# A change to a kernel

A Trainium2 kernel in Tile. Each change is traced through the code before it is run; then its result is given, and at the end why.

## The inputs

From the reference program:

~~~python
D_MODEL = 1024
BATCH = 1
SEQ = 512
DEPTH = 2
CHUNK = 64
Q_BLOCK = 128
D_FF = 2816
RMS_EPS = 1e-6
NEG_INF = -1e30
DIFF_HEADS = 4
DIFF_QK_DIM = 64
DIFF_V_DIM = 2 * DIFF_QK_DIM
SB_HEADS = 4
SB_HEAD_DIM = 128
DIFF_Q_COLS = DIFF_HEADS * 2 * DIFF_QK_DIM
DIFF_V_COLS = DIFF_HEADS * DIFF_V_DIM
SB_COLS = SB_HEADS * SB_HEAD_DIM
ATT_IN_DIM = 2 * DIFF_Q_COLS + DIFF_V_COLS + 3 * SB_COLS
ATT_MIX_DIM = DIFF_V_COLS + SB_COLS
GDN_HEADS = 8
GDN_HEAD_DIM = 128
GDN_CONV = 4
GDN_MIX_DIM = GDN_HEADS * GDN_HEAD_DIM
GDN_QKV_DIM = 3 * GDN_MIX_DIM
GDN_IN_DIM = GDN_QKV_DIM + GDN_MIX_DIM + 2 * GDN_HEADS
N_EVEN = (DEPTH + 1) // 2
N_ODD = DEPTH // 2
kernel_name = 'hybrid_streaming_diff_sb_gdn'
~~~

The reference program's inputs, by name, type and shape:

~~~text
x: float32 [1, 512, 1024]
ffn1_norm: float32 [2, 1024]
ffn1_w_gate: float32 [2, 1024, 2816]
ffn1_w_up: float32 [2, 1024, 2816]
ffn1_w_down: float32 [2, 2816, 1024]
mix_norm: float32 [2, 1024]
att_w_in: float32 [1, 1024, 3072]
diff_lambda: float32 [1, 4, 64]
diff_subln: float32 [1, 128]
att_w_out: float32 [1, 1024, 1024]
gdn_w_in: float32 [1, 1024, 4112]
gdn_conv_w: float32 [1, 4, 3072]
gdn_a_log: float32 [1, 8]
gdn_dt_bias: float32 [1, 8]
gdn_norm: float32 [1, 128]
gdn_w_out: float32 [1, 1024, 1024]
ffn2_norm: float32 [2, 1024]
ffn2_w_gate: float32 [2, 1024, 2816]
ffn2_w_up: float32 [2, 1024, 2816]
ffn2_w_down: float32 [2, 2816, 1024]
final_norm: float32 [1024]
~~~

## The kernel

This version passes the check below. Parts that the changes do not touch are left out, as marked.

~~~python
import math
from contextlib import ExitStack, nullcontext
import concourse.bass as bass
import concourse.tile as tile
from concourse import mybir
from concourse.hw_specs import get_activation_tables
from concourse.masks import make_identity
from concourse._compat import with_exitstack
F32 = mybir.dt.float32
F32R = mybir.dt.float32r
AF = mybir.ActivationFunctionType
ALU = mybir.AluOpType
P = 128
T = 512
D = 1024
KC = D // P
FF = 2816
NF = FF // P
NB = T // P
EPS = 1e-6
NEG = -1e30
EXP_LN_SET = list(get_activation_tables("trn2")).index("natural_log_exp_and_others")
NRAW, NSPL = 3, 3
BASE = 32
BPITCH = BASE * P + BASE
TPITCH = P // BASE * BPITCH
HPITCH = NB * TPITCH
NBLK = NB * P // BASE
ORDER = (3, 2, 1, 0)
W_DIFF, W_SB = 2, 3
A = (10.5, 3, 23.5, 21.5, 36.5, 54.5, 1.7, 58.5, 4, 66.5, 72.5, 72.5)
B = (1.5, 8.5, 30.5, 2.4, 36.5, 3, 48.5)
C = (1.5, 4.5, 8.5, 3, 36.5, 3, 48.5)
E = (1.5, 4.5, 8.5, 1.1)
def interleave(chains, width):
    chains = list(chains)
    live = []
    while chains or live:
        while chains and len(live) < width:
            live.append(chains.pop(0))
        for c in list(live):
            if next(c, live) is live:
                live.remove(c)
def blend(*streams):
    live = [[first, i, pitch, iter(steps)] for i, (steps, first, pitch) in enumerate(streams)]
    while live:
        s = min(live)
        if next(s[3], live) is live:
            live.remove(s)
        else:
            s[0] += s[2]
def side_by_side(*chains):
    live = list(chains)
    while live:
        live = [c for c in live if next(c, live) is not live]
        yield
def in_turn(*chains):
    for c in chains:
        yield from c
class Ordered:
    def __init__(self, tc):
        self.tc, self.engine = tc, tc.nc.tensor
    def matmul(self, *args, **kw):
        return self.tc.keep_in_program_order(self.engine.matmul(*args, **kw))
    def transpose(self, **kw):
        return self.tc.keep_in_program_order(self.engine.transpose(**kw))
class Trunk:
    def __init__(self, ctx, tc):
        self.tc = tc
        self.nc = tc.nc
        self.const = ctx.enter_context(tc.tile_pool(name="const", bufs=1))
        self.xp = ctx.enter_context(tc.tile_pool(name="xp", bufs=1))
        self.wp = ctx.enter_context(tc.tile_pool(name="wp", bufs=4))
        self.np_ = ctx.enter_context(tc.tile_pool(name="np", bufs=2))
        self.ps = ctx.enter_context(tc.tile_pool(name="ps", bufs=2, space=bass.MemoryType.PSUM))
        self.dram = ctx.enter_context(tc.tile_pool(name="dr", bufs=1, space=bass.MemoryType.DRAM))
        self.ahead, self.pending, self.pin = [], [], None
        self.te = self.nc.tensor
        self.x = [self.xp.tile([P, T], F32, name=f"x{c}") for c in range(KC)]
        self.consts()
    def consts(self):
        nc, c = self.nc, self.const
        self.ident = c.tile([P, P], F32, name="ident")
        make_identity(nc, self.ident)
        self.ones = c.tile([P, P], F32, name="ones")
        nc.vector.memset(self.ones, 1.0)
        self.half = {}
        for e in (-0.5, 0.5):
            self.half[e] = c.tile([P, NB], F32, name=f"half{e > 0}")
            nc.vector.memset(self.half[e], e)
    def mm_ps(self):
        return self.ps.tile([P, T], F32, tag="mm", name="mm")
    def a_ps(self):
        return self.ps.tile([P, T], F32, tag="pa", name="pa", bufs=3)
    def b_ps(self):
        return self.ps.tile([P, T], F32, tag="pb", name="pb", bufs=3)
    def load_cols(self, name, srcs, queue):
        nc = self.nc
        n = sum(s.shape[0] for s in srcs)
        raw = self.np_.tile([P, P], F32, tag="colraw", name="colraw")
# ... lines 101 to 104 left out
        ps = self.a_ps()
        nc.tensor.transpose(out=ps[:, :n], in_=raw[:n, :], identity=self.ident[:n, :n])
        t = self.const.tile([P, n], F32, name=name)
        nc.scalar.copy(out=t, in_=ps[:, :n])
        return t
    def rpow(self, out, in_, n, e=-0.5):
        self.nc.gpsimd.tensor_tensor(out, in_, self.half[e][:, :n], op=ALU.pow)
    def panel(self, src, a, b):
        if self.ahead:
            return self.ahead.pop()
        nc = self.nc
        raw = self.wp.tile([P, 1024], F32, tag="raw", name="raw", bufs=NRAW)
        v = raw[:, :a * b].rearrange("p (a b) -> p a b", b=b)
        nc.sync.dma_start(v, src)
        h = self.wp.tile([P, 1024], F32R, tag="wh", name="wh", bufs=NSPL)
        l = self.wp.tile([P, 1024], F32R, tag="wl", name="wl", bufs=NSPL)
        n = a * b
        nc.scalar.copy(out=h[:, :n], in_=raw[:, :n])
        nc.vector.tensor_tensor(l[:, :n], raw[:, :n], h[:, :n].bitcast(F32), op=ALU.subtract)
        return (h[:, :n].rearrange("p (a b) -> p a b", b=b),
                l[:, :n].rearrange("p (a b) -> p a b", b=b))
    def mm3(self, out, lhs, rhs, start, stop):
        (lh, ll), (rh, rl) = lhs, rhs
        self.te.matmul(out, lhsT=lh, rhs=rh, start=start, stop=False)
        self.te.matmul(out, lhsT=lh, rhs=rl, start=False, stop=False)
        self.te.matmul(out, lhsT=ll, rhs=rh, start=False, stop=stop)
    def exp_ln_tables(self):
        nc = self.nc
        ld = nc.scalar.add_instruction(mybir.InstLoadActFuncSet(
            name=nc.get_next_instruction_name(), act_func_set_id=EXP_LN_SET, ins=[], outs=[]))
        dep = mybir.DependencyInfo(mybir.DependencyClass.NoSync, mybir.DependencyReason.DATA)
        self.tc.add_manual_dep(ld.ins, self.last_act.ins.name, dep, reason="tables")
        return ld, dep
    def fetch_x(self, x, b0, b1):
        for b in range(b0, b1):
            self.last_x = self.nc.sync.dma_start(self.xin[b], x[b * P:(b + 1) * P, :])
    def turn_x(self):
        self.xps = [f() for f in (self.mm_ps, self.mm_ps) + (self.a_ps, self.b_ps) * 3]
        for b in range(NB):
            for c in range(KC):
                self.nc.tensor.transpose(out=self.xps[c][:, b * P:(b + 1) * P],
                                         in_=self.xin[b][:, c * P:(c + 1) * P],
                                         identity=self.ident)
    def ahead_of(self, w):
        self.ahead.append(self.panel(self.rows_half(w, 0, 0), 4, 256))
    def split(self, pool, tagh, tagl, src, gain=None, bufs=None):
        nc = self.nc
        kw = {} if bufs is None else {"bufs": bufs}
        h = pool.tile([P, T], F32R, tag=tagh, name=tagh, **kw)
        l = pool.tile([P, T], F32R, tag=tagl, name=tagl, **kw)
        if gain is None:
            nc.scalar.copy(out=h, in_=src)
            nc.vector.tensor_tensor(l, src, h.bitcast(F32), op=ALU.subtract)
        else:
            nc.scalar.activation(h, src, AF.Copy, scale=gain)
            nc.vector.scalar_tensor_tensor(l, src, gain, h.bitcast(F32), ALU.mult, ALU.subtract)
        return h, l
    def prenorm(self, gain, src=None):
        nc = self.nc
# ... lines 164 to 171 left out
        acc = self.np_.tile([P, T], F32, tag="acc", name="acc", bufs=1)
        nc.scalar.activation(acc, self.x[0], AF.Square)
        for c in range(1, KC):
            sq = self.np_.tile([P, T], F32, tag="sq", name="sq")
# ... lines 176 to 178 left out
    def slot(self):
        if self.pending:
            self.pin = self.pending.pop(0)()
    def placed(self):
        return self.tc.issue_after(self.pin) if self.pin else nullcontext()
    def norm_cols(self, acc):
        nc = self.nc
        ps = self.a_ps()
        for b in range(NB):
            mm = nc.tensor.matmul(ps[:, b:b + 1], lhsT=acc[:, b * P:(b + 1) * P],
                                  rhs=self.ones[:, :1], start=b == 0, stop=b == NB - 1)
            self.tc.keep_in_program_order(mm)
        ms = self.np_.tile([P, NB], F32, tag="ms", name="ms")
        nc.vector.tensor_scalar(ms, ps[:, :NB], 1.0 / D, EPS, ALU.mult, ALU.add)
        self.rt = self.np_.tile([P, NB], F32, tag="rt", name="rt")
        self.rpow(self.rt, ms, NB)
        return mm.ins
    def norm_rows(self):
        nc = self.nc
        ps = self.a_ps()
        dg = self.np_.tile([P, T], F32, tag="sq", name="dg")
# ... lines 200 to 205 left out
        self.rb = self.np_.tile([P, T], F32, tag="rb", name="rb", bufs=1)
        self.normed = nc.vector.tensor_copy(self.rb, ps).ins
        return mm.ins
    def rows_half(self, w, kh, col):
        return w[kh * 512:(kh + 1) * 512, col:col + 256].rearrange("(k p) c -> p k c", p=P)
    def proj_pair(self, w, col, mk=None):
        ps = []
        for _ in self.proj_steps(ps, w, col, mk):
            pass
        return ps
    def proj_steps(self, ps, w, col, mk=None):
        ps.extend(f() for f in mk or (self.mm_ps, self.mm_ps))
# ... lines 218 to 230 left out
    def proj_tok(self, w, col):
        ps = [self.mm_ps(), self.mm_ps()]
        for kh in range(2):
            h, l = self.panel(self.rows_half(w, kh, col), 4, 256)
            for j in range(2):
                for i in range(2):
                    b = 2 * j + i
                    s = slice(b * P, (b + 1) * P)
                    for k in range(4):
                        kk = kh * 4 + k
                        xh, xl = self.xn[kk]
                        self.mm3(ps[j][:, i * 256:(i + 1) * 256], (xh[:, s], xl[:, s]),
                                 (h[:, k], l[:, k]), kk == 0 and i == 0, kk == KC - 1 and i == 1)
        return ps
    def add_out(self, *args):
        for _ in self.out_steps(*args):
            pass
# ... lines 248 to 266 left out
    def ffn(self, wg, wu, wd, last=None):
        nc = self.nc
        with ExitStack() as st:
            pool = st.enter_context(self.tc.tile_pool(name="ffn", bufs=2))
            f0 = 0
            for size in (12, 10):
                hid = []
                for f in range(f0, f0 + size, 2):
                    g = self.proj_pair(wg, f * P)
                    u = self.proj_pair(wu, f * P, (self.a_ps, self.b_ps))
                    for j in range(2):
                        gr = pool.tile([P, T], F32, tag="gr", name="gr")
                        nc.vector.tensor_tensor(gr, g[j], self.rb, op=ALU.mult)
                        sg = pool.tile([P, T], F32, tag="sg", name="sg")
                        self.last_act = nc.scalar.activation(sg, gr, AF.Silu)
                        ur = pool.tile([P, T], F32, tag="ur", name="ur")
                        nc.vector.tensor_tensor(ur, u[j], self.rb, op=ALU.mult)
                        hd = pool.tile([P, T], F32, tag="hd", name="hd")
# ... lines 285 to 288 left out
                if last is None:
                    self.add_out(hid, wd, f0 * P, 0.5, (self.a_ps, self.a_ps, self.b_ps, self.b_ps))
                else:
                    self.add_tok(hid, wd, f0 * P, 0.5, f0 and self.finish(pool, *last))
                f0 += size
    def to_tokens(self, pool):
        nc = self.nc
        self.xt = []
        for b in range(NB):
            t = pool.tile([P, D], F32, name=f"xt{b}", bufs=1)
# ... lines 299 to 306 left out
    def add_tok(self, parts, w, row0, factor, after=None):
        nc = self.nc
        n = len(parts)
        for dh in range(2):
            ps = [self.a_ps(), self.a_ps(), self.b_ps(), self.b_ps()]
            starts = list(range(0, n, 2))
            groups = [[f0] for f0 in starts[:-NSPL]] + [starts[-NSPL:]]
            for group in groups if dh else [[f0] for f0 in starts]:
                ws = [self.panel(w[row0 + f0 * P:row0 + (f0 + 2) * P, dh * 512:(dh + 1) * 512]
                                 .rearrange("(k p) c -> p k c", p=P), 2, 512) for f0 in group]
# ... lines 317 to 328 left out
    def finish(self, pool, gain, out):
        nc = self.nc
        gb = pool.tile([P, D], F32, name="gfin", bufs=1)
        nc.scalar.dma_start(gb, gain.rearrange("(o d) -> o d", o=1).broadcast_to([P, D]))
        sums = [pool.tile([P, 2], F32, name=f"fss{b}", bufs=1) for b in range(NB)]
        halves = slice(0, T), slice(T, D)
        def step(b, hf):
            x, ss = self.xt[b], sums[b]
            sq = self.np_.tile([P, T], F32, tag="sq", name="sq")
            nc.scalar.activation(sq, x[:, halves[hf]], AF.Square, accum_out=ss[:, hf:hf + 1])
            if hf == 0:
                nc.vector.tensor_scalar(ss[:, 0:1], ss[:, 0:1], 1.0 / D, EPS, ALU.mult, ALU.add)
                nc.vector.tensor_tensor(x[:, halves[0]], x[:, halves[0]], gb[:, halves[0]],
                                        op=ALU.mult)
                return
            ms = pool.tile([P, 1], F32, tag="fms", name="fms")
            nc.vector.scalar_tensor_tensor(ms, ss[:, 1:2], 1.0 / D, ss[:, 0:1], ALU.mult, ALU.add)
            r = pool.tile([P, 1], F32, tag="fr", name="fr")
            self.rpow(r, ms, 1)
            nc.scalar.activation(x[:, halves[0]], x[:, halves[0]], AF.Copy, scale=r)
            nc.vector.scalar_tensor_tensor(x[:, halves[1]], x[:, halves[1]], r, gb[:, halves[1]],
                                           ALU.mult, ALU.mult)
            nc.sync.dma_start(out[b * P:(b + 1) * P, :], x)
        return step
    def even_mixer(self, gain, w_in, lamp, subln, w_out, layer):
        nc = self.nc
        lam_init = 0.8 - 0.6 * math.exp(-0.3 * layer)
        self.prenorm(gain)
        with ExitStack() as st:
            pool = st.enter_context(self.tc.tile_pool(name="att", bufs=2))
            one = st.enter_context(self.tc.tile_pool(name="att1", bufs=1))
            ld, dep = self.exp_ln_tables()
            qp = self.proj_pair(w_in, 0)
            with self.tc.issue_after(self.normed):
                lp = one.tile([P, 256], F32, name="lp")
                nc.scalar.dma_start(lp, lamp.rearrange("a b -> (a b)").rearrange("(o d) -> o d", o=1)
                                    .broadcast_to([P, 256]))
                pr = one.tile([P, 2, 64], F32, name="lpr")
                lpv = lp.rearrange("p (a t d) -> p a t d", a=2, t=2)
                nc.vector.tensor_tensor(pr, lpv[:, :, 0], lpv[:, :, 1], op=ALU.mult)
                ls = one.tile([P, 2], F32, name="ls")
                nc.vector.tensor_reduce(ls, pr, mybir.AxisListType.X, ALU.add)
                le = one.tile([P, 2], F32, name="le")
                ex = nc.scalar.activation(le, ls, AF.Exp)
                self.tc.add_manual_dep(ex.ins, ld.ins.name, dep, reason="tables")
                lam = one.tile([P, 1], F32, name="lam")
                nc.vector.tensor_tensor(lam, le[:, 0:1], le[:, 1:2], op=ALU.subtract)
                nc.vector.tensor_scalar(lam, lam, lam_init, None, ALU.add)
                di = pool.tile([P, T], mybir.dt.int32, tag="s", name="di", bufs=4)
                nc.gpsimd.iota(di, pattern=[[-1, T]], base=384, channel_multiplier=1)
                dist = one.tile([P, T], F32, name="dist")
                nc.vector.tensor_copy(dist, di)
                nc.scalar.activation(dist, dist, AF.Abs)
                chm = one.tile([P, T], F32, name="chm")
                nc.vector.memset(chm, 0.0)
                nc.vector.memset(chm[0:64, 448:512], NEG)
                strict = one.tile([P, T], F32, name="strict")
                nc.gpsimd.memset(strict, 0.0)
                nc.gpsimd.affine_select(out=strict, in_=strict, pattern=[[-1, T]],
                                        compare_op=ALU.is_gt, fill=NEG, base=384, channel_multiplier=1)
                sub8 = one.tile([P, 1], F32, name="sub8")
                nc.vector.tensor_scalar(sub8, subln, 1.0 - lam_init, None, ALU.mult)
            mix = [None] * 8
            for grp in range(4):
                diff = grp < 2
                base = 0 if diff else 1536
                hp = grp % 2
                if grp:
                    qp = self.proj_pair(w_in, base + hp * 256)
                qT, kT = [], []
                for j in range(2):
                    t = pool.tile([P, T], F32, tag="qT", name="qT", bufs=4)
                    nc.vector.scalar_tensor_tensor(t, qp[j], 0.125 if diff else 128 ** -0.5,
                                                   self.rb, ALU.mult, ALU.mult)
                    qT.append(t)
                kp = self.proj_pair(w_in, base + 512 + hp * 256)
                for j in range(2):
                    t = pool.tile([P, T], F32, tag="kT", name="kT", bufs=4)
                    nc.vector.tensor_tensor(t, kp[j], self.rb, op=ALU.mult)
                    kT.append(t)
                vp = self.proj_tok(w_in, base + 1024 + hp * 256)
                v = []
                for b in range(NB):
                    t = one.tile([P, 256], F32, name=f"v{b}", tag=f"v{b}", bufs=2)
# ... lines 413 to 416 left out
                if diff:
# ... lines 418 to 423 left out
                    for h, H in zip(hs, Hs):
                        mix[h] = self.diff_finish(pool, one, H, h, sub8)
                else:
                    for h in hs:
                        mix[4 + h] = one.tile([P, T], F32, name=f"mf{4 + h}")
# ... lines 429 to 431 left out
    def mix_out(self, mix, w_out):
        for a, b in ((0, 6), (6, 8)):
            sp = [self.split(self.xp, f"xnh{h}", f"xnl{h}", mix[h]) for h in range(a, b)]
            self.add_out(sp, w_out, a * P, 1.0, (self.mm_ps, self.mm_ps))
    def diff_head(self, pool, h):
        bias = pool.tile([P, T], F32, tag="bias", name="bias")
        return dict(ss=pool.tile([P, NB], F32, tag="ss", name="ss"), bias=bias,
                    osb=pool.tile([P, T], F32, tag="osb", name="osb"))
    def diff_block(self, pool, H, h, i, qT, kT, v, lam):
# ... lines 441 to 443 left out
        for c in range(2):
# ... lines 445 to 448 left out
            s = pool.tile([P, T], F32, tag="s", name="s", bufs=4)
# ... lines 450 to 452 left out
        for s in ss:
            mx = pool.tile([P, 1], F32, tag="mx", name="mx", bufs=4)
            nc.vector.tensor_reduce(mx, s[:, :n], mybir.AxisListType.X, ALU.max, negate=True)
            e = pool.tile([P, T], F32, tag="e", name="e", bufs=6)
            sm = pool.tile([P, 1], F32, tag="sm", name="sm", bufs=4)
            nc.scalar.activation(e[:, :n], s[:, :n], AF.Exp, bias=mx, accum_out=sm)
            r = pool.tile([P, 1], F32, tag="rsm", name="rsm", bufs=6)
# ... lines 460 to 476 left out
        sq = pool.tile([P, P], F32, tag="osq", name="osq")
# ... lines 478 to 480 left out
    def diff_finish(self, pool, one, H, h, sub8):
        nc = self.nc
        osb = H["osb"]
        ms = pool.tile([P, NB], F32, tag="ms", name="ms")
        nc.vector.tensor_scalar(ms, H["ss"], 1.0 / P, EPS, ALU.mult, ALU.add)
        r = pool.tile([P, NB], F32, tag="rms", name="rms")
# ... lines 487 to 492 left out
        mf = one.tile([P, T], F32, name=f"mf{h}")
        nc.scalar.activation(mf, pt, AF.Copy, scale=sub8)
        return mf
    def trans_block(self, pool, a, i):
        nc = self.nc
        n = (i + 1) * P
        pt = self.a_ps()
        for j in range(i + 1):
            s = slice(j * P, (j + 1) * P)
            nc.tensor.transpose(out=pt[:, s], in_=a[:, s], identity=self.ident)
        aT = pool.tile([P, T], F32, tag="aT", name="aT", bufs=3)
        nc.any.tensor_copy(aT[:, :n], pt[:, :n])
        return aT
    def sb_block(self, pool, mf, h, i, qT, kT, v, strict):
        nc = self.nc
        n = (i + 1) * P
        ps = self.b_ps()
        nc.tensor.matmul(ps[:, :n], lhsT=qT[:, i * P:(i + 1) * P], rhs=kT[:, :n],
                         start=True, stop=True)
        z = pool.tile([P, T], F32, tag="z", name="z", bufs=3)
        nc.vector.tensor_tensor(z[:, :n], ps[:, :n], strict[:, (3 - i) * P:], op=ALU.add)
        e = pool.tile([P, T], F32, tag="e", name="e", bufs=6)
        nc.scalar.activation(e[:, :n], z[:, :n], AF.Abs)
        yield
        nc.scalar.activation(e[:, :n], e[:, :n], AF.Exp, scale=-1.0)
        nc.scalar.activation(e[:, :n], e[:, :n], AF.Ln, bias=1.0)
        yield
        s = pool.tile([P, T], F32, tag="s", name="s", bufs=4)
        nc.vector.scalar_tensor_tensor(s[:, :n], z[:, :n], 0.0, e[:, :n], ALU.max, ALU.add)
        yield
        r = pool.tile([P, T], F32, tag="r", name="r", bufs=3)
        nc.vector.tensor_tensor_scan(r[:, :n][:, ::-1], self.ones[:, 0:1].broadcast_to([P, n]),
                                     s[:, :n][:, ::-1], 0.0, ALU.mult, ALU.add)
        yield
        nc.vector.tensor_tensor(r[:, :n], z[:, :n], r[:, :n], op=ALU.subtract)
        nc.scalar.activation(r[:, :n], r[:, :n], AF.Exp)
        yield
        aT = self.trans_block(pool, r, i)
        yield
        po = self.a_ps()
        for j in range(i + 1):
            nc.tensor.matmul(po[:, :P], lhsT=v[j][:, h % 2 * P:(h % 2 + 1) * P],
                             rhs=aT[:, j * P:(j + 1) * P], start=j == 0, stop=j == i)
        nc.any.tensor_copy(mf[:, i * P:n], po[:, :P])
        yield
    def odd_mixer(self, gain, w_in, conv, a_log, dt_bias, gnorm, w_out):
        nc = self.nc
        H = 8
        self.prenorm(gain)
        with ExitStack() as st:
            pool = st.enter_context(self.tc.tile_pool(name="gdn", bufs=2))
            one = st.enter_context(self.tc.tile_pool(name="gdn1", bufs=1))
            self.te = Ordered(self.tc)
            n = H // 2
            Ks = [[{}, {}] for _ in range(n)]
            keys, queries, values = (
                lambda p, sec=sec: self.gdn_proj(pool, Ks[p], sec, p, w_in, conv)
                for sec in (1, 0, 2))
            gate = lambda p: self.gdn_gate(pool, Ks[p], p, w_in)
            out = lambda p: self.gdn_out(Ks[p], p, w_out)
            prep = lambda p: side_by_side(*(self.gdn_keys(pool, G, 2 * p + j, K)
                                            for j, K in enumerate(Ks[p])))
            base = lambda p: self.gdn_base(pool, G, Ks[p])
            turned = lambda p: (self.gdn_values(pool, K) for K in Ks[p])
            scan = lambda p: side_by_side(*(self.gdn_head(pool, G, 2 * p + j, K)
                                            for j, K in enumerate(Ks[p])))
            gated = lambda p: (self.gdn_gated(pool, K, gnorm) for K in Ks[p])
            decays = lambda p: self.gdn_decays(pool, one, G, 2 * p, 2 * p + 2)
            blend((keys(0), 0, 1))
            ba = self.gdn_gates(pool, w_in)
            blend((queries(0), 0, 1))
            G = self.gdn_setup(pool, one, ba, a_log, dt_bias)
            blend((in_turn(values(0), keys(1), queries(1), values(1), gate(0)), 0, 1),
                  (decays(0), 0, 0), (prep(0), A[0], A[1]), (turned(0), A[2], 1), (base(0), A[3], .8),
                  (decays(1), A[4], 1), (scan(0), A[5], A[6]), (prep(1), A[7], A[8]),
                  (decays(2), A[9], 1), (decays(3), A[10], 1), (base(1), A[11], .8))
            blend((in_turn(keys(2), queries(2), values(2), gate(1), out(0)), 0, 1),
                  (turned(1), B[0], 1), (gated(0), B[1], 1),
                  (scan(1), B[2], B[3]), (prep(2), B[4], B[5]), (base(2), B[6], .8))
            blend((in_turn(keys(3), queries(3), values(3), gate(2), out(1)), 0, 1),
                  (turned(2), C[0], 1), (gated(1), C[1], 1),
                  (scan(2), C[2], C[3]), (prep(3), C[4], C[5]), (base(3), C[6], .8))
            blend((in_turn(gate(3), out(2)), 0, 1),
                  (turned(3), E[0], 1), (gated(2), E[1], 1), (scan(3), E[2], E[3]))
            blend((gated(3), 0, 1))
            self.te = nc.tensor
            blend((out(3), 0, 1))
    def gdn_proj(self, pool, Ks, sec, p, w_in, conv):
        ps = []
        yield from self.proj_steps(ps, w_in, sec * D + p * 256)
        for j, K in enumerate(Ks):
            K["qkv"[sec]] = self.gdn_conv(pool, ps[j], sec, 2 * p + j, conv)
    def gdn_gate(self, pool, Ks, p, w_in):
        nc = self.nc
        ps = []
        yield from self.proj_steps(ps, w_in, 3 * D + p * 256)
        for j, K in enumerate(Ks):
            K["y"] = pool.tile([P, T], F32, tag="gy", name="gy", bufs=2)
            nc.vector.tensor_tensor(K["y"], ps[j], self.rb, op=ALU.mult)
            nc.scalar.activation(K["y"], K["y"], AF.Silu)
    def gdn_out(self, Ks, p, w_out):
        yield from self.out_steps([K["mix"] for K in Ks], w_out, p * 256, 1.0,
                                  (self.mm_ps, self.mm_ps))
    def gdn_gated(self, pool, K, gnorm):
        y = K["y"]
        pm = self.a_ps()
        for b in range(NB):
            s = slice(b * P, (b + 1) * P)
            self.te.transpose(out=pm[:, s], in_=K["on"][:, s], identity=self.ident)
        self.nc.vector.scalar_tensor_tensor(y, pm, gnorm, y, ALU.mult, ALU.mult)
        K["mix"] = self.split(pool, "mixh", "mixl", y, bufs=3)
    def gdn_gates(self, pool, w_in):
        nc = self.nc
        raw = pool.tile([P, KC, 16], F32, tag="lb", name="baw", bufs=1)
        nc.sync.dma_start(raw, w_in[:, 4096:4112].rearrange("(k p) c -> p k c", p=P))
        bh = pool.tile([P, KC, 16], F32R, tag="rr", name="bah", bufs=1)
        bl = pool.tile([P, KC, 16], F32R, tag="tmp", name="bal", bufs=1)
        nc.scalar.copy(out=bh, in_=raw)
        nc.vector.tensor_tensor(bl, raw, bh.bitcast(F32), op=ALU.subtract)
        ps = self.a_ps()
        for k in range(KC):
            self.mm3(ps[:16, :], (bh[:, k], bl[:, k]), self.xn[k], k == 0, k == KC - 1)
        return ps
    def gdn_setup(self, pool, one, ba, a_log, dt_bias):
        nc = self.nc
        G = {}
        z = pool.tile([16, T], F32, tag="t", name="gz")
        nc.vector.tensor_tensor(z, ba[:16, :], self.rb[:16, :], op=ALU.mult)
        dtb = one.tile([16, 1], F32, name="dtb")
        nega = one.tile([16, 1], F32, name="nega")
        nc.vector.memset(dtb, 0.0)
        nc.vector.memset(nega, 0.0)
        for t, src in ((dtb, dt_bias), (nega, a_log)):
            self.tc.keep_in_program_order(
                nc.sync.dma_start(t[8:16, :], src.rearrange("(h o) -> h o", o=1)))
        nc.scalar.activation(nega, nega, AF.Exp)
        nc.vector.tensor_scalar(nega, nega, -1.0, None, ALU.mult)
        y = pool.tile([16, T], F32, tag="gb", name="gyy", bufs=2)
        nc.vector.tensor_scalar(y, z, dtb, None, ALU.add)
        e = pool.tile([16, T], F32, tag="gb", name="ge", bufs=2)
        nc.scalar.activation(e, y, AF.Abs)
        nc.scalar.activation(e, e, AF.Exp, scale=-1.0)
        nc.scalar.activation(e, e, AF.Ln, bias=1.0)
        nc.vector.scalar_tensor_tensor(y, y, 0.0, e, ALU.max, ALU.add)
        nc.vector.tensor_scalar(y, y, nega, None, ALU.mult)
        rm = pool.tile([16, T], F32, tag="on", name="rm")
        nc.vector.memset(rm, 1.0)
        nc.vector.memset(rm.rearrange("p (b c) -> p b c", c=P)[:, :, 0:1], 0.0)
        gc = pool.tile([16, T], F32, tag="on", name="gc")
        nc.vector.tensor_tensor_scan(gc, rm, y, 0.0, ALU.mult, ALU.add)
        nc.scalar.activation(z, z, AF.Tanh, scale=0.5)
        nc.vector.tensor_scalar(z, z, 0.5, 0.5, ALU.mult, ALU.add)
        gd = self.dram.tile([8, T], F32, name="gd")
        nc.scalar.dma_start(gd, gc[8:16, :])
        for nm, src in (("gct", gc), ("bt", z)):
            pt = self.a_ps()
            for b in range(NB):
                self.te.transpose(out=pt[:, b * 16:(b + 1) * 16], in_=src[:, b * P:(b + 1) * P],
                                    identity=self.ident[:16, :16])
            t = one.tile([P, NB, 16], F32, name=nm)
            nc.vector.tensor_copy(t, pt[:, :64].rearrange("p (b h) -> p b h", h=16))
            G[nm] = t
        G["gct"] = gct = G["gct"][:, :, 8:16]
        G["eg"] = one.tile([P, NB, 8], F32, name="eg")
        nc.scalar.activation(G["eg"], gct, AF.Exp)
        G["neg"] = one.tile([P, NB, 8], F32, name="neg")
        nc.vector.tensor_scalar(G["neg"], G["eg"], -1.0, None, ALU.mult)
        low = one.tile([P, P], F32, name="low")
        nc.gpsimd.memset(low, 0.0)
        nc.gpsimd.affine_select(out=low, in_=low, pattern=[[1, P]], compare_op=ALU.is_ge,
                                fill=NEG, base=0, channel_multiplier=-1)
        G["egl"] = one.tile([P, NB, 8], F32, name="egl")
        G["kdc"] = one.tile([P, NB, 8], F32, name="kdc")
        G["du"] = []
        G["gd"], G["low"] = gd, low
        eye = one.tile([P, BASE // 4, BASE], F32, name="eye")
        nc.gpsimd.memset(eye, 0.0)
        for q in range(4):
            rows = eye[q * NBLK * 2:(q + 1) * NBLK * 2].rearrange("p i j -> p (i j)")
            nc.gpsimd.memset(rows[:, q::BASE + 4], 1.0)
        G["eye"] = eye
        z0 = pool.tile([P, T], F32, tag="on", name="z0")
        nc.vector.memset(z0, 0.0)
        G["rd"] = self.dram.tile([2 * HPITCH], F32, name="rd")
        for j in range(2):
            nc.scalar.dma_start(self.rows_of(G["rd"], j), z0.rearrange("p (t s) -> p t s", s=P))
        return G
    def gdn_decays(self, pool, one, G, h0, h1):
        nc = self.nc
        S, big, v3, rep = self.gdn_tools(pool)
        gct = G["gct"]
        for h in range(h0, h1):
            gb = big("gb", bufs=2)
            nc.sync.dma_start(gb, G["gd"][h:h + 1, :].broadcast_to([P, T]))
            du = one.tile([P, T], F32, name=f"du{h}")
            for b in range(NB):
                self.tc.keep_in_program_order(nc.vector.scalar_tensor_tensor(
                    du[:, S[b]], gb[:, S[b]], gct[:, b, h:h + 1], G["low"],
                    ALU.subtract, ALU.add))
            self.tc.keep_in_program_order(nc.scalar.activation(du, du, AF.Exp))
            G["du"].append(du)
            gl = gb[:, P - 1::P]
            nc.scalar.activation(G["egl"][:, :, h], gl, AF.Exp)
            nc.vector.tensor_tensor(G["kdc"][:, :, h], gl, gct[:, :, h], op=ALU.subtract)
            yield
        nc.scalar.activation(G["kdc"][:, :, h0:h1], G["kdc"][:, :, h0:h1], AF.Exp)
    def rows_of(self, d, j):
        return bass.AP(tensor=d.tensor, offset=d.offset + j * HPITCH,
                       ap=[[P, P], [TPITCH, NB], [1, P]])
    def blocks_of(self, d, first=0, step=1):
        return bass.AP(tensor=d.tensor, offset=d.offset + first * P,
                       ap=[[BPITCH, 2 * NBLK], [step * P, BASE // step], [1, BASE]])
    def gdn_conv(self, pool, ps, sec, h, conv):
        nc = self.nc
        xp = pool.tile([P, T + 3], F32, tag="cx", name="cx")
        nc.vector.memset(xp[:, 0:3], 0.0)
        nc.vector.tensor_tensor(xp[:, 3:], ps, self.rb, op=ALU.mult)
        y = pool.tile([P, T], F32, tag="cy", name="cy")
        w = lambda i: conv[:, i * 24 + sec * 8 + h:i * 24 + sec * 8 + h + 1]
        nc.scalar.activation(y, xp[:, 0:T], AF.Copy, scale=w(0))
        for i in range(1, 4):
            nc.vector.scalar_tensor_tensor(y, xp[:, i:i + T], w(i), y, ALU.mult, ALU.add)
        o = pool.tile([P, T], F32, tag=f"c{sec}", name="c", bufs=2 if sec == 2 else 4)
        nc.scalar.activation(o, y, AF.Silu)
        return o
    def gdn_tools(self, pool):
        S = [slice(b * P, (b + 1) * P) for b in range(NB)]
        big = lambda tag, **kw: pool.tile([P, T], F32, tag=tag, name=tag, **kw)
        v3 = lambda t: t.rearrange("p (b c) -> p b c", c=P)
        rep = lambda t: t.rearrange("p (o c) -> p o c", o=1).broadcast_to([P, NB, P])
        return S, big, v3, rep
    def gdn_keys(self, pool, G, h, K):
        nc = self.nc
        S, big, v3, rep = self.gdn_tools(pool)
        du, kT, qT = G["du"][h], K["k"], K["q"]
        small = lambda tag: pool.tile([P, NB], F32, tag=tag, name=tag, bufs=4)
        pk = self.a_ps()
        for b in range(NB):
            self.te.transpose(out=pk[:, S[b]], in_=kT[:, S[b]], identity=self.ident)
        sk, br, kd = small("sk"), small("br"), small("kd")
        for b in range(NB):
            sq = pool.tile([P, P], F32, tag="gosq", name="gosq", bufs=1)
            nc.scalar.activation(sq, pk[:, S[b]], AF.Square, accum_out=sk[:, b:b + 1])
        nc.vector.tensor_scalar(sk, sk, 1e-6, None, ALU.add)
        nc.vector.reciprocal(br, sk)
        vs = small("vs")
        self.rpow(vs, sk, NB, 0.5)
        nc.vector.tensor_tensor(br, br, G["bt"][:, :, h], op=ALU.mult)
        nc.vector.tensor_tensor(kd, br, G["kdc"][:, :, h], op=ALU.mult)
        K["vs"] = vs
        kdec = big("kdec", bufs=4)
        for b in range(NB):
            nc.scalar.activation(kdec[:, S[b]], pk[:, S[b]], AF.Copy, scale=kd[:, b:b + 1])
        yield
        yield
        pl = self.a_ps()
        for b in range(NB):
            self.te.matmul(pl[:, S[b]], lhsT=kT[:, S[b]], rhs=kT[:, S[b]], start=b == 0, stop=b == 3)
        iu = big("iu", bufs=4)
        K.update(kdec=kdec, iu=iu)
        for b in range(NB):
            nc.vector.scalar_tensor_tensor(iu[:, S[b]], pl[:, S[b]], br[:, b:b + 1],
                                           du[:, S[b]], ALU.mult, ALU.mult)
        yield
        pq = self.a_ps()
        for b in range(NB):
            self.te.matmul(pq[:, S[b]], lhsT=kT[:, S[b]], rhs=qT[:, S[b]], start=b == 0, stop=b == 3)
        aq = du
        for b in range(NB):
            nc.vector.scalar_tensor_tensor(aq[:, S[b]], pq[:, S[b]], br[:, b:b + 1],
                                           du[:, S[b]], ALU.mult, ALU.mult)
        yield
        yield
        pn = self.a_ps()
        for b in range(NB):
            self.te.transpose(out=pn[:, S[b]], in_=qT[:, S[b]], identity=self.ident)
        sn = small("sn")
        for b in range(NB):
            sq = pool.tile([P, P], F32, tag="gosq", name="gosq", bufs=1)
            nc.scalar.activation(sq, pn[:, S[b]], AF.Square, accum_out=sn[:, b:b + 1])
        eq = small("eq")
        nc.vector.tensor_scalar(eq, sn, P * EPS, 1e-6 * P * EPS, ALU.mult, ALU.add)
        K.update(aq=aq, eq=eq)
    def gdn_values(self, pool, K):
        nc = self.nc
        vT = K["v"]
        S, big, v3, rep = self.gdn_tools(pool)
        pv = self.a_ps()
        for b in range(NB):
            self.te.transpose(out=pv[:, S[b]], in_=vT[:, S[b]], identity=self.ident)
        vb = big("vb", bufs=2)
        for b in range(NB):
            nc.scalar.activation(vb[:, S[b]], pv[:, S[b]], AF.Copy, scale=K["vs"][:, b:b + 1])
        K["vb"] = vb
    def gdn_base(self, pool, G, Ks):
        nc = self.nc
        n = BASE
        iud = self.dram.tile([2 * HPITCH], F32, tag="iud", name="iud", bufs=2)
        for j, K in enumerate(Ks):
            nc.scalar.dma_start(self.rows_of(iud, j), K["iu"].rearrange("p (t s) -> p t s", s=P))
        lb = pool.tile([P, n, n], F32, tag="lb", name="lb", bufs=1)
        rr = pool.tile([P, n // 4, n], F32, tag="rr", name="rr", bufs=1)
        tmp = pool.tile([P, 9 * n], F32, tag="tmp", name="tmp", bufs=1)
        quarters = [slice(q * 2 * NBLK, (q + 1) * 2 * NBLK) for q in range(4)]
        for s in quarters:
            nc.scalar.dma_start(lb[s], self.blocks_of(iud))
        nc.scalar.copy(out=rr, in_=G["eye"])
        for j in range(n - 1):
            m, k = n - 1 - j, j // 4 + 1
            sh = [P, k, m]
            p = tmp[:, :k * m].rearrange("p (a b) -> p a b", b=m)
# ... lines 804 to 810 left out
        for j, K in enumerate(Ks):
            K["r"] = pool.tile([P, T], F32, tag="r", name="r", bufs=3)
            nc.scalar.dma_start(K["r"].rearrange("p (t s) -> p t s", s=P), self.rows_of(G["rd"], j))
        yield
    def gdn_head(self, pool, G, h, K):
        nc = self.nc
        S, big, v3, rep = self.gdn_tools(pool)
        iu, r, kT, kdec, qT, aq, vb = (K[x] for x in ("iu", "r", "k", "kdec", "q", "aq", "vb"))
        t = big("t")
        nc.vector.transpose(out=t, in_=r)
        for m in (32, 64):
# ... lines 822 to 824 left out
            pp = pool.tile([P, NB, m], F32, tag="pp", name="pp")
            p1v = p1[:, :NB * m].rearrange("p (b c) -> p b c", c=m)
            blocks = [(slice(a, a + m), slice(a + m, a + 2 * m)) for a in pairs]
            for e, o in blocks:
                for b in range(NB):
                    self.te.matmul(p1v[o, b], lhsT=v3(iu)[e, b, o], rhs=v3(t)[e, b, e],
                                   start=b == 0, stop=b == 3)
            for e, o in blocks:
# ... lines 833 to 850 left out
        yield
        vn, on = vb, big("on")
        state = None
        ss = pool.tile([P, NB], F32, tag="gss", name="gss")
        for b in range(NB):
# ... lines 856 to 867 left out
            if b < NB - 1:
                pS = self.b_ps()
                self.te.matmul(pS[:, :P], lhsT=kdec[:, S[b]], rhs=vn[:, S[b]], start=True, stop=True)
                state = pool.tile([P, P], F32, tag="state", name="state", bufs=4)
                if b:
                    nc.vector.scalar_tensor_tensor(state, old, G["egl"][:, b, h:h + 1], pS[:, :P],
                                                   ALU.mult, ALU.add)
                else:
                    nc.vector.tensor_copy(state, pS[:, :P])
                yield
# ... lines 878 to 880 left out
            if b == 0:
                nc.scalar.copy(out=on[:, S[b]], in_=new)
            else:
                self.te.matmul(past, lhsT=qT[:, S[b]], rhs=old, start=False, stop=True)
                nc.scalar.copy(out=on[:, S[b]], in_=new)
                nc.vector.scalar_tensor_tensor(on[:, S[b]], past, G["eg"][:, b, h:h + 1],
                                               on[:, S[b]], ALU.mult, ALU.add)
            sq = pool.tile([P, P], F32, tag="gosr", name="gosr", bufs=1)
            nc.scalar.activation(sq, on[:, S[b]], AF.Square, accum_out=ss[:, b:b + 1])
            yield
        a2 = pool.tile([P, NB], F32, tag="a2", name="a2")
        nc.vector.scalar_tensor_tensor(a2, ss, 1.0 / P, K["eq"], ALU.mult, ALU.add)
        rs = pool.tile([P, NB], F32, tag="rs", name="rs")
        self.rpow(rs, a2, NB)
        for b in range(NB):
            nc.scalar.activation(on[:, S[b]], on[:, S[b]], AF.Copy, scale=rs[:, b:b + 1])
        K["on"] = on
@with_exitstack
def trunk_kernel(ctx, tc, x, ffn1_norm, ffn1_w_gate, ffn1_w_up, ffn1_w_down, mix_norm, att_w_in,
# ... lines 900 to 904 left out
    pool = xin.enter_context(tc.tile_pool(name="xin", bufs=1))
    k.xin = [pool.tile([P, D], F32, name=f"xr{b}") for b in range(NB)]
# ... lines 907 to 914 left out
    for layer in range(2):
        if layer == 0:
            k.prenorm(n(0, 0), k.xps)
            xin.close()
            with tc.issue_after(k.last_x.ins):
                conv = k.load_cols("conv", [gdn_conv_w[0].rearrange("i (c p) -> (i c) p", p=P)],
                                   tc.nc.sync)
                head = k.load_cols("head", [diff_subln, gdn_norm], tc.nc.sync)
        else:
            k.prenorm(n(0, layer))
        k.ffn(ffn1_w_gate[layer], ffn1_w_up[layer], ffn1_w_down[layer])
        if layer % 2 == 0:
            k.even_mixer(n(1, layer), att_w_in[0], diff_lambda[0], head[:, 0:1], att_w_out[0], layer)
        else:
            k.odd_mixer(n(1, layer), gdn_w_in[0], conv, gdn_a_log[0], gdn_dt_bias[0],
                        head[:, 1:2], gdn_w_out[0])
        k.prenorm(n(2, layer))
        k.ffn(ffn2_w_gate[layer], ffn2_w_up[layer], ffn2_w_down[layer],
              last=(final_norm, out[0]) if layer == 1 else None)
_INS = ['x', 'ffn1_norm', 'ffn1_w_gate', 'ffn1_w_up', 'ffn1_w_down', 'mix_norm', 'att_w_in',
        'diff_lambda', 'diff_subln', 'att_w_out', 'gdn_w_in', 'gdn_conv_w', 'gdn_a_log',
        'gdn_dt_bias', 'gdn_norm', 'gdn_w_out', 'ffn2_norm', 'ffn2_w_gate', 'ffn2_w_up',
        'ffn2_w_down', 'final_norm']
_OUTS = [((1, 512, 1024), 'float32')]
def kernel(**inputs):
# ... lines 940 to 946 left out
    for name in _INS:
        a = _np.ascontiguousarray(inputs[name])
        arrays[f"in_{name}_dram"] = a
        args.append(nc.dram_tensor(f"in_{name}_dram", a.shape, _mybir.dt.from_np(a.dtype), kind="ExternalInput").ap())
    for i, (shape, dtype) in enumerate(_OUTS):
        dt = _mybir.dt.from_np(_np.dtype(dtype))
        args.append(nc.dram_tensor(f"out_{i}_dram", shape, dt, kind="ExternalOutput").ap())
# ... lines 954 to 956 left out
    got = tuple(r.results[0][f"out_{i}_dram"] for i in range(len(_OUTS)))
    return got[0]
~~~

## The check

Each version is built for the chip and then run in the instruction-level simulator with its race detector on. The run must end, and the outputs must be finite and agree with the reference within bounds. A version can fail by a data race, a semaphore race, a deadlock, NaN or inf, wrong values, a read of memory that it has not written, or a refusal by the build. The simulator fills memory that was never written with NaN and refuses most reads of bytes that still belong to an earlier tile. Tile gives a tile its slot at its first write; tiles of one tag take their slots in the order in which the code first writes them, while other ready work may be reordered; a deadlock over slots is found when the kernel is built.

## Change 1, to the kernel above

~~~diff
--- before.py
+++ after.py
@@ -28,10 +28,16 @@
 NBLK = NB * P // BASE
 ORDER = (3, 2, 1, 0)
 W_DIFF, W_SB = 2, 3
-A = (10.5, 3, 23.5, 21.5, 36.5, 54.5, 1.7, 58.5, 4, 66.5, 72.5, 72.5)
-B = (1.5, 8.5, 30.5, 2.4, 36.5, 3, 48.5)
-C = (1.5, 4.5, 8.5, 3, 36.5, 3, 48.5)
-E = (1.5, 4.5, 8.5, 1.1)
+PLAN = (
+    ("decays", 0, 0, 0), ("prep", 0, 10.5, 3), ("turned", 0, 23.5, 1), ("base", 0, 21.5, .8),
+    ("decays", 1, 46.5, 1), ("decays", 2, 50.5, 1), ("decays", 3, 54.5, 1),
+    ("prep", 1, 60.5, 3), ("base", 1, 72.5, .8), ("scan", 0, 84.5, 1.7),
+    ("turned", 1, 120.5, 1), ("gated", 0, 122.5, 1), ("scan", 1, 124.5, 2),
+    ("prep", 2, 126.5, 3), ("base", 2, 138.5, .8),
+    ("turned", 2, 164.5, 1), ("gated", 1, 168.5, 1), ("scan", 2, 186.5, 2),
+    ("prep", 3, 194.5, 3), ("base", 3, 206.5, .8),
+    ("turned", 3, 226.5, 1), ("gated", 2, 241.5, 1), ("scan", 3, 244.5, 1.4), ("gated", 3, 271.5, 1),
+)
 def interleave(chains, width):
     chains = list(chains)
     live = []
@@ -558,23 +564,17 @@
                                             for j, K in enumerate(Ks[p])))
             gated = lambda p: (self.gdn_gated(pool, K, gnorm) for K in Ks[p])
             decays = lambda p: self.gdn_decays(pool, one, G, 2 * p, 2 * p + 2)
+            G = {}
             blend((keys(0), 0, 1))
             ba = self.gdn_gates(pool, w_in)
             blend((queries(0), 0, 1))
-            G = self.gdn_setup(pool, one, ba, a_log, dt_bias)
-            blend((in_turn(values(0), keys(1), queries(1), values(1), gate(0)), 0, 1),
-                  (decays(0), 0, 0), (prep(0), A[0], A[1]), (turned(0), A[2], 1), (base(0), A[3], .8),
-                  (decays(1), A[4], 1), (scan(0), A[5], A[6]), (prep(1), A[7], A[8]),
-                  (decays(2), A[9], 1), (decays(3), A[10], 1), (base(1), A[11], .8))
-            blend((in_turn(keys(2), queries(2), values(2), gate(1), out(0)), 0, 1),
-                  (turned(1), B[0], 1), (gated(0), B[1], 1),
-                  (scan(1), B[2], B[3]), (prep(2), B[4], B[5]), (base(2), B[6], .8))
-            blend((in_turn(keys(3), queries(3), values(3), gate(2), out(1)), 0, 1),
-                  (turned(2), C[0], 1), (gated(1), C[1], 1),
-                  (scan(2), C[2], C[3]), (prep(3), C[4], C[5]), (base(3), C[6], .8))
-            blend((in_turn(gate(3), out(2)), 0, 1),
-                  (turned(3), E[0], 1), (gated(2), E[1], 1), (scan(3), E[2], E[3]))
-            blend((gated(3), 0, 1))
+            self.gdn_setup(pool, one, G, ba, a_log, dt_bias)
+            filler = in_turn(*(f(p) for f, p in (
+                (values, 0), (keys, 1), (queries, 1), (values, 1), (gate, 0), (keys, 2), (queries, 2),
+                (values, 2), (gate, 1), (out, 0), (keys, 3), (queries, 3), (values, 3), (gate, 2),
+                (out, 1), (gate, 3), (out, 2))))
+            stages = dict(decays=decays, prep=prep, base=base, turned=turned, scan=scan, gated=gated)
+            blend((filler, 0, 1), *((stages[f](p), first, pitch) for f, p, first, pitch in PLAN))
             self.te = nc.tensor
             blend((out(3), 0, 1))
     def gdn_proj(self, pool, Ks, sec, p, w_in, conv):
@@ -613,9 +613,8 @@
         for k in range(KC):
             self.mm3(ps[:16, :], (bh[:, k], bl[:, k]), self.xn[k], k == 0, k == KC - 1)
         return ps
-    def gdn_setup(self, pool, one, ba, a_log, dt_bias):
-        nc = self.nc
-        G = {}
+    def gdn_setup(self, pool, one, G, ba, a_log, dt_bias):
+        nc = self.nc
         z = pool.tile([16, T], F32, tag="t", name="gz")
         nc.vector.tensor_tensor(z, ba[:16, :], self.rb[:16, :], op=ALU.mult)
         dtb = one.tile([16, 1], F32, name="dtb")
@@ -627,9 +626,9 @@
                 nc.sync.dma_start(t[8:16, :], src.rearrange("(h o) -> h o", o=1)))
         nc.scalar.activation(nega, nega, AF.Exp)
         nc.vector.tensor_scalar(nega, nega, -1.0, None, ALU.mult)
-        y = pool.tile([16, T], F32, tag="gb", name="gyy", bufs=2)
+        y = pool.tile([16, T], F32, tag="r", name="gyy", bufs=3)
         nc.vector.tensor_scalar(y, z, dtb, None, ALU.add)
-        e = pool.tile([16, T], F32, tag="gb", name="ge", bufs=2)
+        e = pool.tile([16, T], F32, tag="r", name="ge", bufs=3)
         nc.scalar.activation(e, y, AF.Abs)
         nc.scalar.activation(e, e, AF.Exp, scale=-1.0)
         nc.scalar.activation(e, e, AF.Ln, bias=1.0)
@@ -676,13 +675,12 @@
         G["rd"] = self.dram.tile([2 * HPITCH], F32, name="rd")
         for j in range(2):
             nc.scalar.dma_start(self.rows_of(G["rd"], j), z0.rearrange("p (t s) -> p t s", s=P))
-        return G
     def gdn_decays(self, pool, one, G, h0, h1):
         nc = self.nc
         S, big, v3, rep = self.gdn_tools(pool)
         gct = G["gct"]
         for h in range(h0, h1):
-            gb = big("gb", bufs=2)
+            gb = big("on")
             nc.sync.dma_start(gb, G["gd"][h:h + 1, :].broadcast_to([P, T]))
             du = one.tile([P, T], F32, name=f"du{h}")
             for b in range(NB):
@@ -712,7 +710,7 @@
         nc.scalar.activation(y, xp[:, 0:T], AF.Copy, scale=w(0))
         for i in range(1, 4):
             nc.vector.scalar_tensor_tensor(y, xp[:, i:i + T], w(i), y, ALU.mult, ALU.add)
-        o = pool.tile([P, T], F32, tag=f"c{sec}", name="c", bufs=2 if sec == 2 else 4)
+        o = pool.tile([P, T], F32, tag=f"c{sec}", name="c", bufs=2 if sec == 2 else 6)
         nc.scalar.activation(o, y, AF.Silu)
         return o
     def gdn_tools(self, pool):
@@ -748,7 +746,7 @@
         pl = self.a_ps()
         for b in range(NB):
             self.te.matmul(pl[:, S[b]], lhsT=kT[:, S[b]], rhs=kT[:, S[b]], start=b == 0, stop=b == 3)
-        iu = big("iu", bufs=4)
+        iu = big("iu")
         K.update(kdec=kdec, iu=iu)
         for b in range(NB):
             nc.vector.scalar_tensor_tensor(iu[:, S[b]], pl[:, S[b]], br[:, b:b + 1],
~~~

### Trace

1. The diff, hunk by hunk.
   - Constants: `A`, `B`, `C`, `E` are replaced by `PLAN`, whose rows are (stage, pair, first, pitch).
   - `odd_mixer`: `G = {}` is made early, `gdn_setup` fills it, the separate blends of the middle section become one blend, and `filler` is one `in_turn`.
   - `gdn_setup` takes `G`, and no longer makes or returns it.
   - `gyy` and `ge` move from tag `gb` (2 slots) to tag `r` (3 slots).
   - `gdn_decays`: `gb` moves from its own tag to tag `on`, with the pool default of 2.
   - `gdn_conv`: tags `c0` and `c1` go from 4 to 6 slots, and `c2` stays at 2.
   - `gdn_keys`: tag `iu` goes from 4 slots to the default of pool `gdn`, `bufs=2`.

2. Is `G` filled before any stage reads it? `gdn_decays`, `gdn_keys`, `gdn_base` and `gdn_head` all contain `yield`, so calling them runs nothing, and `turned` and `gated` are generator expressions. Their first `next` happens inside the large `blend`, after `self.gdn_setup(pool, one, G, ...)`. The same dict object is passed everywhere, and `G["du"] = []` is set in setup. The missing `return G` is harmless because nothing assigns the result.

3. Does `G["du"][h]` exist for each `prep`? The append order is decays(0) from 0, decays(1) from 46.5, decays(2) from 50.5 and decays(3) from 54.5. A decays stream has two yields at pitch 1, so decays(1) is exhausted at 48.5. `prep(1)` starts at 60.5, so indices 2 and 3 are present. `decays(0)` with pitch 0 finishes before 10.5. The list order matches the head numbers.

4. Tag `r` in setup. `gyy` and `ge` take two of three slots. Their last readers are the `Ln`, `ALU.max` and `mult` lines and `tensor_tensor_scan(gc, rm, y, ...)`, all in setup. `K["r"]` comes much later from `gdn_base`, so the slots come back without any later stage.

5. Tag `on`. Setup writes `rm`, `gc` and `z0`, whose readers are all in setup. Each `gb` is then read by the `du` lines, by the `egl` activation and by the `kdc` subtract, inside one trip of `gdn_decays`. All eight `gb` tiles come before 84.5, where `scan(0)` starts and the `on` tiles of `gdn_head` follow. A decays chain never waits for a scan.

6. Space. A `[P, T]` F32 tile takes 2048 bytes per partition. `c0` and `c1` add 4 tiles, tag `gb` drops 2 and tag `iu` drops 2. The net change is 0 bytes.

7. Tag `iu` with 2 slots. Writers: `iu = big("iu")` and then `nc.vector.scalar_tensor_tensor(iu[:, S[b]], pl[:, S[b]], br[:, b:b + 1], du[:, S[b]], ...)`. Readers: the DMA of `gdn_base` and, in `gdn_head`, `self.te.matmul(p1v[o, b], lhsT=v3(iu)[e, b, o], ...)`. Call the tiles iu0 to iu7 by head. `prep(0)` has pitch 3 from 10.5: segment one at 10.5, an empty one at 13.5, and the `pl`/`iu` segment at 16.5. iu0 and iu1 fill both slots there.
   `prep(1)` runs its segments at 60.5, 63.5 (empty), 66.5 (`pl`, `iu`), 69.5 (`pq`, `aq`), 72.5 (empty) and 75.5 (`pn`). So iu2 and iu3 are asked for at 66.5. The slots of iu0 and iu1 return only when all accessors are done, and the last of these are matmuls of `scan(0)`, which the code reaches at 84.5.

8. Is a first write ahead of the release in code order already a deadlock? Not by itself. Ready work may be reordered, so `scan(0)` could be scheduled while the write of iu2 waits. The question is whether anything forces `scan(0)`'s matmuls behind something that needs iu2.

9. TensorE order. `self.te = Ordered(self.tc)` is in force through the large blend, and its `matmul` and `transpose` both go through `keep_in_program_order`. Hence `scan(0)`'s matmuls come after every `self.te` call of `prep(1)`: `pk`, `pl`, `pq` and `pn` for both heads. Each needs an `a_ps` tile, tag `pa`, `bufs=3`.

10. First count of the `pa` slots during `prep(1)`. `side_by_side` runs head 2 and then head 3 in each round.
    - Round at 66.5: pl for head 2 takes one slot, pl for head 3 a second. Their only readers are the `iu` writes, which wait, so both slots stay held.
    - Round at 69.5: pq for head 2 takes the third slot. Taken alone, its reader `aq` would drain it, and pq for head 3 and both `pn` tiles could pass through that one slot.
    On this count the build would get through. The operands of `aq` still need checking.

11. Correction to step 10: `aq = du` is an alias, not a new tile. The line `nc.vector.scalar_tensor_tensor(aq[:, S[b]], pq[:, S[b]], br[:, b:b + 1], du[:, S[b]], ...)` overwrites `du`. The earlier `iu` line of the same head reads `du[:, S[b]]`, so the `aq` write has a write-after-read dependency on the `iu` write. While iu2 has no slot, `aq` for head 2 cannot run, and pq of head 2 keeps the third `pa` slot.

12. The cycle, closed link by link.
    - pq for head 3 needs a fourth `pa` slot, and pl2, pl3 and pq2 hold all three.
    - pl2 and pq2 wait for the `iu` write of head 2, pq2 through `du`. pl3 waits for the write of iu3.
    - iu2 waits for a slot held by iu0 or iu1.
    - iu0 and iu1 wait for the `p1v` matmuls of `scan(0)`.
    - those matmuls are kept behind the pq matmul of head 3 on TensorE.
    No engine choice or reordering breaks this, because each link is a data dependency, a slot or a kept order.

13. Could the left-out lines break it? Lines 822 to 824 and 833 to 850 of `gdn_head` are left out, but the printed `lhsT=v3(iu)[e, b, o]` read is enough to hold iu0 and iu1. Could another `pa` tile be released to help? Every earlier tile may already be released and the total is still three. The order of `scan(0)` against `prep(1)` comes from `blend`, which takes the stream with the smallest position: 69.5 is reached before 84.5 whatever the filler's length.

14. Why the previous schedule does not meet this: four `iu` slots let iu2 and iu3 be written with iu0 and iu1 live, so `pl`, `aq` and `pq` drained without `scan(0)`.

15. Remaining places, briefly. `c0`/`c1` with 6 slots hold pairs 0, 1 and 2, and pair 3 reuses the slots of pair 0. `vb` keeps 2 slots, with `turned(1)` at 120.5. Whether `scan(0)` is through by then depends on yields in left-out lines. `out(p)` reads `K["mix"]` at its start, and its position depends on the unseen length of `proj_steps` and `out_steps`. The `vb` question does not matter before the cycle of step 12. In `prep(2)`, iu4 comes at 132.5 against `scan(1)` from 124.5, which is possibly the same hazard and is met later.

16. Weighing. Steps 2 to 6 close. The `iu` cut combined with `aq = du`, three `pa` slots and the ordered TensorE gives a certain slot cycle, found while the kernel is built and before any value is computed. The forecast is a deadlock.

Verdict before the run: it deadlocks (chance of passing: 5 in 100).

### Result

The version deadlocked.

~~~text
DeadlockException: Deadlock detected!
Tile raw_11473 (needed by I-11474, InstDMACopy from kernel.py::124) is waiting for a slot of tag 'raw' (without tag= or offset=, a tile's tag is its name) of pool 'wp' (bufs=3); all of that tag's slots are held by raw_11181, raw_11297, raw_11381.
Tile iu_10920 (needed by I-10921, InstTensorScalarPtr from kernel.py::752) is waiting for a slot of tag 'iu' (without tag= or offset=, a tile's tag is its name) of pool 'gdn' (bufs=2); all of that tag's slots are held by iu_10380, iu_10390.
Tile wh_11183 (needed by I-11185, InstTensorCopy from kernel.py::128) is waiting for a slot of tag 'wh' (without tag= or offset=, a tile's tag is its name) of pool 'wp' (bufs=3); all of that tag's slots are held by wh_10902, wh_10970, wh_11071.
Tile rr_11888 (needed by I-11894, InstTensorCopy from kernel.py::797) is waiting for a slot of tag 'rr' (without tag= or offset=, a tile's tag is its name) of pool 'gdn' (bufs=1); all of that tag's slots are held by rr_10981.
Tile cx_11451 (needed by I-11452, InstMemset from kernel.py::706) is waiting for a slot of tag 'cx' (without tag= or offset=, a tile's tag is its name) of pool 'gdn' (bufs=2); all of that tag's slots are held by cx_11275, cx_11285.
Tile pa_10953 (needed by I-10954, InstMatmult from kernel.py::70) is waiting for a slot of tag 'pa' (without tag= or offset=, a tile's tag is its name) of pool 'ps' (bufs=3); all of that tag's slots are held by pa_10915, pa_10925, pa_10944.
If the tiles on a line above must be live at the same time, raise bufs= for their tag or give some of them another tag.
  line 952, in kernel: with _tile.TileContext(nc, schedule_with_timeline_sim=True) as tc:
~~~

## Trying a fix

Step 12 found this fault. The message confirms its links: `iu_10920` waits while `iu_10380` and `iu_10390` hold both slots, and `pa_10953` waits behind `pa_10915`, `pa_10925` and `pa_10944`. With two slots, each pair's `iu` writes must follow the previous pair's `iu` matmuls; `PLAN` supplies that order without space.

~~~diff
--- before.py
+++ after.py
@@ -32,7 +32,7 @@
     ("decays", 0, 0, 0), ("prep", 0, 10.5, 3), ("turned", 0, 23.5, 1), ("base", 0, 21.5, .8),
     ("decays", 1, 46.5, 1), ("decays", 2, 50.5, 1), ("decays", 3, 54.5, 1),
-    ("prep", 1, 60.5, 3), ("base", 1, 72.5, .8), ("scan", 0, 84.5, 1.7),
+    ("prep", 1, 60.5, 3), ("base", 1, 72.5, .8), ("scan", 0, 54.5, 1.7),
     ("turned", 1, 120.5, 1), ("gated", 0, 122.5, 1), ("scan", 1, 124.5, 2),
-    ("prep", 2, 126.5, 3), ("base", 2, 138.5, .8),
+    ("prep", 2, 130.5, 3), ("base", 2, 138.5, .8),
     ("turned", 2, 164.5, 1), ("gated", 1, 168.5, 1), ("scan", 2, 186.5, 2),
     ("prep", 3, 194.5, 3), ("base", 3, 206.5, .8),
~~~

`scan(0)` at 54.5, its place before the change, gets eight rounds before `prep(1)` writes `iu` at 66.5. `prep(2)` writes at 136.5, after seven rounds of `scan(1)`; `prep(3)` already follows eight rounds of `scan(2)`. The last `gb` comes at 55.5, ahead of the scan's `on` tiles. Space is unchanged. The yields between the `iu` matmuls are left out, so seven or eight rounds are likely enough, and the filler's later positions remain unproven. Chance of passing: 73 in 100.

The patched version passed the check.

The run confirms that seven or eight rounds suffice, a count that rested on left-out yields. It cures the fault for the check; the patched version was not run on a chip. The merged blend and two `iu` slots stay, but the late start of `scan(0)` at 84.5 is given up. Moving `prep(2)` to 130.5 was not tested alone, so its need is unproven. The `iu` count is another place to mend, if its 4096 bytes are found.

## Why change 1 failed

The deciding rule is that a slot is held until its tile's last use. Where kept TensorE order puts that use behind work that needs the slot, reordering cannot help. It comes from the code and the message. Before the change the lines had two protections: four `iu` slots, and `scan(0)` starting at 54.5, ahead of `prep(1)` at 58.5. The patch restores the early start.

On a chip. The build stops while the instructions are being ordered, so no program exists and nothing reaches a chip.

The trace in hindsight. The forecast of the trace was right, and for the real cause. Steps 11 and 12 decided it. Step 10 is false where it says that "pq for head 3 and both `pn` tiles could pass through that one slot": `pq` of head 2 keeps it, so none pass. Step 11 corrects it.

The recount of 66.5, 69.5, 84.5 and the net of 0 bytes holds. Step 15's doubt about `prep(2)` and `scan(1)` stays open, because the patched version moves `prep(2)` in the same run. Its doubt about `vb` is not settled for a scan at 84.5, since `scan(0)` now starts earlier. Its doubt about `out(p)` rested on left-out lines; the patched version keeps the filler and the `gated` places, and passes.

To carry over. When a schedule change moves a consumer stage later or a tag of its inputs loses slots, place the next pair's first write against the consumer's last read of the tile, then count the PSUM slots held by readers that are blocked, following aliases such as `aq = du`, under the kept TensorE order.
